# A change to a kernel

A Trainium2 kernel in raw Bass. Each change is traced through the code before it is run; then its result is given, and at the end why.

## The inputs

From the reference program:

~~~python
D_MODEL = 1024
BATCH = 1
SEQ = 256
DEPTH = 2
HEAD_DIM = 64
NSA_HEADS = 6
NSA_KV_GROUPS = 2
NSA_REP = NSA_HEADS // NSA_KV_GROUPS
N_BRANCH = 3
CMP_LEN = 32
CMP_STRIDE = 16
CMP_HIDDEN = 2 * HEAD_DIM
SEL_BLOCK = 64
SEL_TOP_N = 16
WINDOW = 512
NSA_Q_BLOCK = 32
MLA_HEADS = 5
MLA_Q_RANK = 256
MLA_KV_RANK = 128
MLA_NOPE_DIM = 64
MLA_ROPE_DIM = 32
MLA_V_DIM = 64
ATTN_Q_BLOCK = 128
RET_HEADS = 5
RET_CHUNK = 128
ROPE_THETA = 500000.0
PARTIAL_ROPE_DIM = HEAD_DIM // 4
RET_THETA = 10000.0
D_FF = 4 * D_MODEL
NORM_EPS = 1e-6
NEG_INF = -1e30
FORCE_SCORE = 1e9
NSA_Q_W = NSA_HEADS * HEAD_DIM
NSA_KV_W = NSA_KV_GROUPS * HEAD_DIM
NSA_GATE_W = NSA_HEADS * N_BRANCH
MLA_OUT_W = MLA_HEADS * MLA_V_DIM
RET_W = RET_HEADS * HEAD_DIM
MIX_WIDTH = NSA_Q_W + MLA_OUT_W + RET_W
IN_SIZES = (NSA_Q_W, NSA_KV_W, NSA_KV_W, NSA_KV_W, NSA_KV_W, NSA_KV_W, NSA_KV_W, NSA_GATE_W,
            MLA_Q_RANK, MLA_KV_RANK, MLA_ROPE_DIM, RET_W, RET_W, RET_W, RET_W)
CTX_LEN = 256
def setup_inputs(seed=0):
    out = dict(first_inputs(seed))
    for name, value in second_inputs(seed + 1).items():
        if name != "x":
            out[name + "_2"] = value
    return out
def setup_inputs(seed=0):
    import zlib
    import numpy as np
    out = dict(_drawn_inputs(seed))
    spreads = {}
    factors = {'ln1_gain': 2.784,
     'cmp_pos_k': 8.0,
     'mla_q_norm': 8.0,
     'mla_kv_norm': 8.0,
     'ret_gn_gain': 6.633,
     'final_gain': 2.807,
     'ctx_2': 3.464,
     'ab_b_ada_2': 8.0,
     'ab_norm_g_2': 8.0,
     'ab_conv_b_2': 8.0,
     'ab_ln_g_2': 8.0,
     'ab_ln_b_2': 8.0,
     'ab_q_norm_g_2': 8.0,
     'ab_k_norm_g_2': 8.0,
     'cd_b_ada_2': 8.0,
     'cd_norm_g_2': 7.008,
     'cd_rpb_2': 8.0}
    for name, (base, spread) in spreads.items():
        noise = np.random.default_rng([zlib.crc32(name.encode()), seed]).standard_normal(out[name].shape)
        drawn = base * np.exp(spread * noise) if base else spread * noise
        out[name] = __import__('jax').numpy.asarray(drawn.astype(out[name].dtype))
    for name, factor in factors.items():
        out[name] = (out[name] * factor).astype(out[name].dtype)
    return out
~~~

## The kernel

This version passes the check below. Parts that the changes do not touch are left out, as marked.

~~~python
from contextlib import ExitStack, contextmanager
import numpy as np
import concourse.bass as bass
from concourse import mybir
F32 = mybir.dt.float32
F32R = mybir.dt.float32r
I32 = mybir.dt.int32
ALU = mybir.AluOpType
ACT = mybir.ActivationFunctionType
AX = mybir.AxisListType
P = 128
D = 1024
KC = D // P
SEQ = 256
TT = SEQ // P
DEPTH = 2
DFF = 4 * D
HD = 64
EPS = 1e-6
# ... lines 20 to 31 left out
BANK = 512
# ... lines 33 to 44 left out
CMP_LP = 16
ROPE_P, ROPE_M, ROPE_R = (0, 8), (8, 24), (24, 56)
ROPE_N = 56
AB_VAL0, AB_GATE0, AB_Q0, AB_K0, AB_V0, AB_Z0, AB_N = 0, 512, 1024, 1536, 1664, 1792, 2816
B_HEADS, B_KV = 8, 2
CONV_W, CONV_PAD = 31, 15
CD_F0, CD_Q0, CD_K0, CD_V0, CD_Z0, CD_N = 0, 512, 1024, 1536, 2048, 3072
D_HEADS, C_GROUPS = 8, 4
# ... lines 53 to 57 left out
ADA_AT = {("ada_turn", 0): (0, 0, 1), ("ada_small", 0): (0, 1, 1), ("ada_mix", 0): (0, 2, 1),
# ... lines 59 to 61 left out
COL_GROUPS, GROUP_COLS = 4, 32
# ... lines 63 to 71 left out
class InOrder:
    def __init__(self, engine, done):
        self.engine, self.done, self.n = engine, done, 0
    def __call__(self, instruction):
        self.n += 1
        instruction.then_inc(self.done, 1)
        self.engine.wait_ge(self.done, self.n)
def slab_plan():
    halves, first, first_part, n_parts = [], {}, {}, 0
# ... lines 81 to 83 left out
    for key, name, at, n in uses:
        first[key], first_part[key] = len(halves), n_parts
        if key in ADA_AT:
            kind, s0, n = ADA_AT[key]
# ... lines 88 to 104 left out
def build_program(nc, dram, out):
    plan, first, first_part = slab_plan()
    with ExitStack() as ctx:
        def sbuf(name, shape, dt=F32):
            return ctx.enter_context(nc.sbuf_tensor(name, shape, dt))
# ... lines 110 to 112 left out
        mixed = sbuf("mixed", [P, 4, D])
        ident = sbuf("ident", [P, P])
        sums = sbuf("sums", [P, 96])
        rstd = sbuf("rstd", [P, 64])
        minus_half = sbuf("minus_half", [P, 40])
        cond_t = sbuf("cond_t", [P, KC, 2])
        select = sbuf("select", [P, GROUP_COLS])
        ada_rows = sbuf("ada_rows", [P, 3 * D])
# ... lines 121 to 132 left out
        banks = ctx.enter_context(nc.psum_tensor("banks", [P, 8, BANK], F32))
        half_landed = [ctx.enter_context(nc.semaphore(f"half_landed{i}")) for i in range(SLOTS)]
        half_used = ctx.enter_context(nc.semaphore("half_used"))
# ... lines 136 to 147 left out
        def load_half(sp, i):
# ... lines 149 to 152 left out
            name, at, c0, width = plan[i]
# ... lines 154 to 166 left out
        def load_behind(sp, key, n_slabs, halves=2):
            for i in range(first[key], first[key] + halves * n_slabs):
                load_half(sp, i + SLOTS)
# ... lines 170 to 228 left out
        def multiply(dst, left, right, first_one, last_one, shares_bank=False):
# ... lines 230 to 234 left out
        def adapt_products(pe, key, j, bank, signal=True):
            for h in range(2):
                i = first[key] + 2 * j + h
                w = ring[:, i % SLOTS, :].rearrange("p (k n) -> p k n", k=KC // 2)
                half_here(pe, i)
                for kk in range(KC // 2):
                    rows = slice(kk * GROUP_COLS, (kk + 1) * GROUP_COLS)
                    mm = nc.tensor.matmul(banks[rows, bank, :], cond_pad[:, h * (KC // 2) + kk, :], w[:, kk, :],
                                          start=(h == 0), stop=(h == 1))
                if signal:
                    mm.then_inc(half_used, 1)
        def keep_adapted(act, key, j, bank, rows):
            act.wait_ge(half_used, first[key] + 2 * j + 2)
            return nc.scalar.copy(rows, banks[:, bank, :])
# ... lines 249 to 253 left out
        def add_biases(kind, s, turned, n=1):
# ... lines 255 to 262 left out
        def keep_busy(bank, n):
            for _ in range(n):
                nc.tensor.matmul(banks[:, bank, 0:P], ident[:], ident[:], start=True, stop=True)
# ... lines 266 to 272 left out
        def stage(*names):
            n_stages[0] += 1
            sems = [nc.alloc_semaphore(f"{n}_{n_stages[0]}") for n in names]
            if of_stage_ahead[0]:
                nc.clear_and_free_semaphores(of_stage_ahead[0])
            of_stage_ahead[0] = sems
            yield sems
        def accumulate(dst, pairs):
            n = len(pairs)
            for i, (lhsT, rhs) in enumerate(pairs):
                mm = nc.tensor.matmul(dst, lhsT, rhs, start=(i == 0), stop=(i == n - 1))
            return mm
        NORM_SIGNALS = ("squares_summed", "norm_step", "norm_rstd", "scaled", "scaled_too", "x_turned", "norm_high",
                        "norm_whole", "norm_low")
        def norm_programs(signals, hidden, tiles, scales, shifts=None, spare=None, load_rest=None, power=None, zeros=None,
# ... lines 288 to 291 left out
            width = T * P
# ... lines 293 to 297 left out
            def turned(c):
# ... lines 299 to 402 left out
        def multiply_slab(pe, key, s, hidden, width, tiles, norm=None, behind=None, tile_done=None):
# ... lines 404 to 422 left out
        def multiply_features(pe, key, s, hidden, tokens, here=None, bank0=None):
# ... lines 424 to 442 left out
        def tile_here(engine, key, s, i, tiles, tile_done):
            if i < len(tiles) - 1:
                engine.wait_ge(tile_done, i + 1)
            else:
                products_done(engine, key, s)
        def products_done(engine, key, s):
            engine.wait_ge(part_used, first_part[key] + 4 * (s + 1))
        VARIANCE = 6
        rstd_rows, turn_row = ada_rows[:, 2 * D:2 * D + BANK], ada_rows[:, 2 * D + BANK:3 * D]
        late_row = rstd_rows
        def transpose_groups(groups, burst, behind=None):
            key, burst_bank, rows, kept_key, kept_rows = burst
            n_kept = ADA_AT[kept_key][2]
# ... lines 456 to 463 stand in the diff
                    if behind is not None:
                        behind(sp)
                @block.tensor
                def _(pe):
                    for g, (blocks, _) in enumerate(groups):
                        if g >= 8:
                            pe.wait_ge((copied0, copied1)[g % 2], (g - 8) // 2 + 1)
                        for j, src in enumerate(blocks):
# ... lines 472 to 484 stand in the diff
                                              rstd[:, 48 + t:49 + t].broadcast_to([P, P]), ident[:], start=True, stop=True)
                    mm.then_inc(spread_ready, 1)
                @block.gpsimd
                def _(pool):
                    pool.wait_ge(variance_ready, 1)
# ... lines 490 to 503 stand in the diff
                def _(act):
                    for g, (_, copies) in enumerate(groups):
                        if g % 2 == 1:
                            act.wait_ge(turned, g + 1)
                            for copy in copies:
                                last = copy(nc.scalar, banks[:, g % 8, :])
                            last.then_inc(copied1, 1)
                    keep_adapted(act, key, 0, burst_bank, rows)
                    act.wait_ge(spread_ready, 1)
                    nc.scalar.copy(rstd_rows, banks[:, SPREAD, :])
        def copy_out(engine, dst, src, scale=None, bias=None):
# ... lines 515 to 523 left out
        def ctx_rows(signals, c0=2, known=False):
            row_sums, row_rstd = sums[:, c0:c0 + 2], rstd[:, c0:c0 + 2]
            ctx_summed, ctx_step, ctx_rstd, ctx_scaled, ctx_scaled_too = signals
            def on_gpsimd(pool):
# ... lines 528 to 530 left out
                nc.gpsimd.tensor_tensor(row_rstd, row_rstd, minus_half[:, 2:4], ALU.pow).then_inc(ctx_rstd, 1)
# ... lines 532 to 552 left out
        def ctx_chunks(signals, hidden, at, scale, shift, spare):
# ... lines 554 to 568 left out
            def lows(dve):
                for c in range(KC + 1):
# ... lines 571 to 577 left out
                    if c >= 1:
                        dve.wait_ge(ctx_whole, c)
                        nc.vector.tensor_tensor(lo[:, c - 1, at:at + SEQ], spare[:, (c - 1) % 2, :],
                                                hi[:, c - 1, at:at + SEQ].bitcast(F32),
                                                ALU.subtract).then_inc(ctx_low, 1)
# ... lines 583 to 586 left out
        def project_features(key, hidden, fgT, qT, kT, v_rows, silu_z, fourier_y, tables, load_bias, mask_bias, norm_of,
                             ctx_norm):
            F, Q, K, V, Z = 0, 1, 2, 3, 4
            own, both = (0, 1), (0, 1, 2, 3)
            wf, dft_c, dft_t = tables
            channels = mixed[:, 0:2, :].rearrange("p a (g t n) -> p (a g) t n", g=2, t=TT)
# ... lines 593 to 626 left out
                def _(pool):
                    right = slice(BANK, 2 * BANK)
                    for t in (2, 3):
                        nc.gpsimd.tensor_tensor(x[:, t, right], mixed[:, t, right], x[:, t, right],
                                                ALU.add).then_inc(ctx_added, 1)
                    norm["gpsimd"](pool)
                    rows["gpsimd"](pool)
# ... lines 634 to 752 left out
        def out_project(key, turned_y, tiles, gates=None, ctx_hidden=None, spare=None, attended=None, own_squares=None):
            beside = ctx_hidden is not None
            own_means, own_start, own_root = sums[:, 0:4], sums[:, 4:6], rstd[:, 0:TT]
            if attended is not None:
                gated_y, silu_z = attended
            y_hi, y_lo = turned_y
            ROWS_BANK = (4, 5, 2, 3)
            with stage("own_added", "own_squared", "own_step", "own_rstd", "gated", "tile_done", "turned_here", "gate_done", "high_ready",
# ... lines 761 to 766 left out
                def rows_turned(g):
                    return banks[:, ROWS_BANK[g], :].rearrange("p (k s) -> p k s", k=2)
                @block.sync
                def _(sp):
                    load_behind(sp, key, 2)
                    if attended is not None:
                        load_behind(sp, "cd_late", 1)
# ... lines 774 to 835 left out
                def _(pool):
                    if own_squares is not None:
                        step = InOrder(pool, own_step)
                        pool.wait_ge(own_squared, 2)
                        step(nc.gpsimd.tensor_scalar(own_start, own_means[:, 0:2], 1.0, EPS, ALU.mult, ALU.add))
                        for t in range(TT):
                            each = own_root[:, t:t + 1]
                            pool.wait_ge(own_squared, 2 + t + 1)
                            step(nc.gpsimd.tensor_tensor(each, own_means[:, 2 + t:3 + t], own_start[:, t:t + 1], ALU.add))
                            nc.gpsimd.tensor_tensor(each, each, minus_half[:, 0:1], ALU.pow).then_inc(own_rstd, 1)
# ... lines 846 to 912 left out
        def attend(units, buffers, aside=None, aside_scalar=None):
            probs, probsT, nmax, total, inverse = buffers
            n_units = len(units)
            S, T, O = 0, 4, 6
# ... lines 917 to 1041 left out
        def attend_turned(units, buffers, finish_vector, finish_scalar):
# ... lines 1043 to 1045 left out
            S, T = 0, 4
# ... lines 1047 to 1171 left out
        def attend_by_feature(units, probs, probsT, finals, gate_chunk, aside, aside_scalar, next_key):
# ... lines 1173 to 1175 left out
            S, T = 0, 4
# ... lines 1177 to 1275 left out
                def _(pool):
                    for w in range(n_units):
                        if on_pool(w):
                            pool.wait_ge(inverted, w + 1)
                            for r, (_, _, c0, n, _, _) in enumerate(units[w]["rows"]):
                                here = probs[w % HELD][:, c0:c0 + n]
                                last = nc.gpsimd.tensor_tensor(
                                    here, here, inverse[:, w % SUMS, r:r + 1].broadcast_to([P, n]), ALU.mult)
                            last.then_inc(scaled_pool, 1)
# ... lines 1285 to 1317 left out
        def rope_steps(dve, step, v, cos, sin, half, temps):
            T, H = v.shape[1], v.shape[2]
# ... lines 1320 to 1333 left out
        def first_block(share_hidden):
            with ExitStack() as local:
                def sb(name, shape, dt=F32):
                    return local.enter_context(nc.sbuf_tensor(name, shape, dt))
# ... lines 1338 to 1345 left out
                flat = sb("flat", [P, 2, CMP_LP, GROUP_COLS])
# ... lines 1347 to 1411 left out
                    def _(sp):
                        sp.dma_start(ident[:], dram["ident"]).then_inc(ident_here, 16)
                        for t in range(TT):
                            sp.dma_start(x[:, t, :], dram["x"][:, t, :]).then_inc(x_tile_here[t], 16)
                        sp.dma_start(feats[:], dram["feats"]).then_inc(feats_here, 16)
                    @block.gpsimd
                    def _(pool):
                        nc.gpsimd.memset(flat[:], 0.0).then_inc(zeros_here, 1)
                        nc.gpsimd.memset(minus_half[:], -0.5)
                        nc.gpsimd.memset(kcT[:], 0.0)
                        nc.gpsimd.memset(rpb_rows[:], 0.0)
                        nc.gpsimd.memset(cond_pad, 0.0).then_inc(padded, 1)
# ... lines 1424 to 1496 left out
        def scope(layer):
            with ExitStack() as local:
                yield lambda name, shape, dt=F32: local.enter_context(nc.sbuf_tensor(f"{name}_{layer}", shape, dt))
# ... lines 1500 to 1526 left out
                def _(sp):
                    norm["sync"](sp)
                    sp.dma_start(gn_gain[:], dram["gn_gain"][layer:layer + 1, :].broadcast_to([P, RET_H * HD])
                                 ).then_inc(gain_here, 16)
                    load_behind(sp, key, n_slabs)
                    sp.wait_ge(gain_here, 16)
                    sp.wait_ge(loaded, n_loaded[0])
                @block.tensor
                def _(pe):
                    norm["tensor"](pe)
                    for s in range(n_slabs):
                        if s >= 2:
                            pe.wait_ge(evacuated, s - 1)
                        multiply_slab(pe, key, s, hidden, widths[s], (0, 1), norm,
                                      tile_done=tile_done if s == n_slabs - 1 else None)
                    keep_busy(7, 3)
# ... lines 1543 to 1575 left out
                def _(pool):
                    norm["gpsimd"](pool)
                    step = InOrder(pool, pool_step)
                    pool.wait_ge(sums_ready, 1)
                    step(nc.gpsimd.tensor_scalar(rstd[:, 0:4], sums[:, 0:4], EPS, None, ALU.add))
                    nc.gpsimd.tensor_tensor(rstd[:, 0:4], rstd[:, 0:4], minus_half[:, 0:4], ALU.pow).then_inc(rstd_ready, 1)
# ... lines 1582 to 1685 left out
                def _(sp):
                    for i in range(first["ada_turn", layer], first["ada_mix", layer]):
                        load_half(sp, i + SLOTS)
# ... lines 1689 to 1894 left out
                def _(sp):
                    load_behind(sp, ada_key, 1)
                    if layer == 0:
                        load_const(sp, x[:, TT:2 * TT, :], dram["ctx"])
# ... lines 1899 to 1995 left out
                def _(act):
                    act.wait_ge(shifted, 1)
                    nc.scalar.activation(p, s, ACT.Exp).then_inc(exp_ready, 1)
                    keep_adapted(act, ada_key, 0, ADA, adapted(2)).then_inc(kept, 1)
                    act.wait_ge(ret_values, RET_H)
                    for t in range(TT):
                        nc.scalar.activation(sq[:, t, :], retained(t), ACT.Square).then_inc(squared, 1)
                    for g, (_, copies) in enumerate(groups):
                        act.wait_ge(heads_turned, g + 1)
                        for copy in copies:
                            last = copy(nc.scalar, banks[:, HEADS[g % 3], :])
                        last.then_inc(heads_copied, 1)
                @block.gpsimd
                def _(pool):
                    step = InOrder(pool, pool_step)
                    pool.wait_ge(sums_ready, TT)
                    step(nc.gpsimd.tensor_scalar(rstd[:, 0:NR], kept_sums, 1.0 / HD, EPS, ALU.mult, ALU.add))
                    nc.gpsimd.tensor_tensor(rstd[:, 0:NR], rstd[:, 0:NR], minus_half[:, 0:NR],
                                            ALU.pow).then_inc(rstd_ready, 1)
        def feed_forward(layer, sb2, hidden, norm_of, ctx_hidden):
# ... lines 2016 to 2028 left out
            with stage("relu_ready", "square_ready", "high_ready", "u_ready", "tile_done", "weights_here", "weights_half",
# ... lines 2030 to 2072 left out
                def _(pe):
# ... lines 2074 to 2091 left out
                    def down(i, g):
                        pe.wait_ge(u_ready, g + 1)
                        for q in range(4):
                            pe.wait_ge(part_ready, first_part[key] + 4 * i + q + 1)
                            wh, wl = [w.rearrange("p k n -> p (k n)") for w in part(key, 4 * i + q)]
                            for t in range(TT):
                                tok = slice(t * P, (t + 1) * P)
# ... lines 2099 to 2246 left out
        def project_and_norm(key, turned_y, tiles, gate, gain, squares, last_chunk):
# ... lines 2248 to 2250 left out
            with stage("gain_here", "gated", "added", "tile_done", "squared", "pool_step", "rstd_ready", "gained",
# ... lines 2252 to 2256 left out
                def _(sp):
                    sp.dma_start(gain, dram["final_norm_g"].broadcast_to([P, D])).then_inc(gain_here, 16)
                    load_behind(sp, key, 2)
                    for t in tiles:
                        sp.wait_ge(left_normed, t + 1)
                        sp.wait_ge(right_normed, t + 1)
                        sp.dma_start(out[0, t * P:(t + 1) * P, :], finished[:, t, :]).then_inc(stored, 16)
                    sp.wait_ge(stored, 16 * TT)
                @block.tensor
                def _(pe):
                    def here(pe, q):
                        if q == 3:
                            pe.wait_ge(y_low, 1)
                    for s in range(2):
                        multiply_slab(pe, key, s, turned_y, BANK, tiles, norm={"before_pair": here},
                                      tile_done=tile_done if s else None)
                @block.scalar
                def _(act):
# ... lines 2275 to 2278 left out
                    for s in range(2):
                        for t in tiles:
                            act.wait_ge(added, 2 * s + t + 1)
                            nc.scalar.activation(squares[:, 2 * s + t, :], x[:, t, s * BANK:(s + 1) * BANK], ACT.Square, scale=D ** -0.5,
                                                 accum_out=means[:, 2 * s + t:2 * s + t + 1]).then_inc(squared, 1)
                    for t in tiles:
                        act.wait_ge(gained, 2 + t + 1)
                        act.wait_ge(rstd_ready, t + 1)
                        half = finished[:, t, BANK:2 * BANK]
                        nc.scalar.activation(half, half, ACT.Copy, scale=here[:, t:t + 1]).then_inc(right_normed, 1)
                @block.gpsimd
                def _(pool):
                    step = InOrder(pool, pool_step)
                    pool.wait_ge(squared, 2)
                    step(nc.gpsimd.tensor_scalar(start, means[:, 0:2], 1.0, EPS, ALU.mult, ALU.add))
                    for t in tiles:
                        each = here[:, t:t + 1]
                        pool.wait_ge(squared, 2 + t + 1)
                        step(nc.gpsimd.tensor_tensor(each, means[:, 2 + t:3 + t], start[:, t:t + 1], ALU.add))
                        nc.gpsimd.tensor_tensor(each, each, minus_half[:, 0:1], ALU.pow).then_inc(rstd_ready, 1)
                @block.vector
                def _(dve):
# ... lines 2301 to 2308 left out
                    def gain_it(s, i, t):
                        cols = slice(s * BANK, (s + 1) * BANK)
                        dve.wait_ge(added, 2 * s + i + 1)
                        nc.vector.tensor_tensor(finished[:, t, cols], x[:, t, cols], gain[:, cols],
                                                ALU.mult).then_inc(gained, 1)
# ... lines 2314 to 2330 left out
                    for i, t in enumerate(tiles):
                        dve.wait_ge(rstd_ready, t + 1)
                        half = finished[:, t, 0:BANK]
                        nc.vector.tensor_scalar(half, half, here[:, t:t + 1], None, ALU.mult).then_inc(left_normed, 1)
        def second_block(shared_hidden, free_shared):
            with ExitStack() as local:
                def sb(name, shape, dt=F32):
                    return local.enter_context(nc.sbuf_tensor(name, shape, dt))
# ... lines 2339 to 2342 left out
                sc = [[scales[:, kind, v, :] for v in range(2)] for kind in range(2)]
                sh = [[ada[:, kind, 0:8, v] for v in range(2)] for kind in range(2)]
                with scope("ab") as sb2:
# ... lines 2346 to 2350 left out
                    gained = sb2("gained_axial", [P, 2, 4, TT, HD // 2])
                    gain_cols = sb2("gain_cols", [P, 8])
                    ln_cols = sb2("ln_cols", [P, 16])
                    silu_z = [proj[:, c // 2, AB_Z0 + c % 2 * BANK:AB_Z0 + (c % 2 + 1) * BANK] for c in range(KC)]
                    conv_y = mixed[:, :, 0:BANK]
                    with scope("ab") as sb3:
                        conv_w = sb3("conv_w", [P, 4, CONV_W + 1])[:, :, 0:CONV_W]
# ... lines 2358 to 2367 stand in the diff
                                        lambda engine, bank, i=i: copy_out(engine, hT[:, i, SEQ:2 * SEQ],
                                                                           bank[:, SEQ:2 * SEQ],
                                                                           scale=gain_cols[:, i // 4:i // 4 + 1])])
                                      for i in range(5)], ("cd_turn", 5, turn_row, "cd_heads", proj[:, 0:2, 0:BANK]),
                                     scatter_bias)
                    units = []
                    for g in range(B_KV):
                        pairs = [(i, kv) for i in (2 * g, 2 * g + 1) for kv in range(B_KV)]
                        vs = [[proj[:, t, AB_V0 + kv * HD:AB_V0 + (kv + 1) * HD] for t in range(4)]
                              for kv in range(B_KV)]
# ... lines 2378 to 2392 left out
                    with scope("ab_attend") as sb3:
# ... lines 2394 to 2423 left out
                        def finish_conv_scalar(vector_step, scalar_step):
                            yield
                            for c in range(4):
                                nc.scalar.wait_ge(vector_step, c + 1)
                                nc.scalar.activation(tanh_y[:, c, :], conv_y[:, c, :], ACT.Tanh,
                                                     scale=ln_cols[:, 8 + c:9 + c],
                                                     bias=ln_cols[:, 12 + c:13 + c]).then_inc(scalar_step, 1)
                                yield
                            yield from (None,) * 3
                            for c in range(4):
                                nc.scalar.wait_ge(vector_step, 4 + 3 * (c + 1))
                                nc.scalar.copy(y_hi[:, c, :], conv_y[:, c, :]).then_inc(scalar_step, 1)
# ... lines 2436 to 2444 left out
                own = (0, 1)
                with scope("cd") as sb2:
                    y_fourier, y_attend = (mixed[:, i, :].rearrange("p (f s) -> p f s", s=SEQ) for i in (3, 0))
                    qT, silu_z = sb2("qT", [P, D_HEADS // 2, SEQ]), sb2("silu_z", [P, KC, SEQ])
# ... lines 2449 to 2545 left out
        def convolved(c):
            return mixed[:, c, 0:SEQ]
# ... lines 2548 to 2556 stand in the diff
            n_taps = 4 * CONV_W
            H = B_HEADS + B_KV
            HEADS_A_PART = 8
# ... lines 2560 to 2569 stand in the diff
                norm = norm_programs(signals, hidden, *norm_of, spare=spare)
                @block.sync
                def _(sp):
                    sp.dma_start(conv_w, dram["conv_w"]).then_inc(weights_here, 16)
                    sp.dma_start(head_gains[:], dram["rows"][:, 2 * BANK:2 * BANK + 2 * HD].broadcast_to([P, 2 * HD])
# ... lines 2575 to 2579 left out
                                     allow_slow_non_contiguous=True).then_inc(tables_here, 16)
                    sp.dma_start(ln_cols[:, 0:8], dram["rows"][0, 0:2 * BANK].rearrange("(c p) -> p c", p=P),
                                 allow_slow_non_contiguous=True).then_inc(ln_here, 16)
# ... lines 2583 to 2588 stand in the diff
                    norm["gpsimd"](pool)
                    zero_pads(uT, zeroed)
                    step = InOrder(pool, pool_step)
                    pool.wait_ge(tables_here, 96)
                    for kind in range(2):
                        g1, g2 = (head_gains[:, kind * HD + h * HD // 2:kind * HD + (h + 1) * HD // 2].unsqueeze(1)
                                  .broadcast_to([P, TT, HD // 2]) for h in range(2))
                        for i, (table, gain) in enumerate(((0, g1), (1, g2), (0, g2), (1, g1))):
                            nc.gpsimd.tensor_tensor(gained[:, kind, i, :, :], axial[:, table, :, :], gain, ALU.mult)
                    pool.wait_ge(sums_ready, 4 * H)
# ... lines 2599 to 2605 stand in the diff
                        pe.wait_ge(part_ready, first_part[key] + 4 * KV + q + 1)
                        wh, wl = part(key, 4 * KV + q)
                        for kk in range(2):
                            k = 2 * q + kk
                            for t in tiles:
                                cols = slice(t * P, (t + 1) * P)
# ... lines 2612 to 2619 left out
                def multiply_last_gates(pe):
                    hi, lo = hidden
                    s = KV + 2
                    for q in range(4):
                        pe.wait_ge(part_ready, first_part[key] + 4 * s + q + 1)
                        wh, wl = part(key, 4 * s + q)
                        for f in range(2):
                            for kk in range(2):
                                k = 2 * q + kk
                                cols = slice(f * P, (f + 1) * P)
                                mm = multiply(banks[:, Z_BANK[6 + f], :], (wh[:, kk, cols], wl[:, kk, cols]),
                                              (hi[:, k, :], lo[:, k, :]), k == 0, k == KC - 1)
                            if q == 3 and f == 0:
# ... lines 2633 to 2646 stand in the diff
                    multiply_features(pe, key, 0, hidden, SEQ, norm["before_pair"])
                    multiply_features(pe, key, 1, hidden, SEQ)
                    pe.wait_ge(glu_ready, 1)
# ... lines 2650 to 2657 left out
                def _(act):
# ... lines 2659 to 2670 left out
                    for q in range(4 * n_slabs):
# ... lines 2672 to 2674 left out
                        if q == 13:
                            products_done(act, key, Q)
                            for t in tiles:
                                nc.scalar.copy(proj[:, t, AB_Q0:AB_Q0 + BANK], banks[:, t, :]).then_inc(evacuated, 1)
# ... lines 2679 to 2694 left out
                        for i in range(max(n0, 0), min(n0 + HEADS_A_PART, 4 * H)):
                            n = squares_in_order[i]
                            c0 = AB_Q0 + n % H * HD
                            nc.scalar.activation(squares[:], proj[:, n // H, c0:c0 + HD], ACT.Square,
# ... lines 2699 to 2704 stand in the diff
                        nc.scalar.activation(mixed[:, c, BANK:2 * BANK], conv_y[:, c, :],
                                             ACT.Square).then_inc(squared, 1)
                    act.wait_ge(chunk_done, 1)
# ... lines 2708 to 2713 stand in the diff
                    norm["vector"](dve, lambda pair: split_lo(dve, key, 1) if pair == 0 else None)
                    def gate(s):
                        dve.wait_ge(tanh_ready, s + 1)
# ... lines 2717 to 2721 left out
                    def gate_z(n):
                        dve.wait_ge(z_tanh, n + 1)
                        nc.vector.scalar_tensor_tensor(out=silu_z[n],
# ... lines 2725 to 2730 stand in the diff
                    taps = convolution_taps(uT, convolved, conv_w, conv_b, tap_done, glu_ready)
                    for q in range(4 * n_slabs):
                        split_own(split_lo, dve, key, q)
# ... lines 2734 to 2739 left out
                        if q == 12:
                            dve.wait_ge(ln_here, 16)
                            nc.vector.tensor_scalar(ln_cols[:, 8:16], ln_cols[:, 0:8], 0.5, None, ALU.mult)
                        if q == 17:
# ... lines 2744 to 2755 stand in the diff
                    nc.vector.scalar_tensor_tensor(out=conv_y[:, :, SEQ:2 * SEQ], in0=ctx, scalar=2.0 / BANK,
                                                   in1=ada_rows[:, 2 * D:3 * D].rearrange("p (c s) -> p c s", c=4),
                                                   op0=ALU.mult, op1=ALU.add).then_inc(centred, 1)
                    nc.vector.scalar_tensor_tensor(out=conv_y[:, :, 0:SEQ], in0=own, scalar=2.0 / BANK,
                                                   in1=conv_y[:, :, 0:SEQ], op0=ALU.mult, op1=ALU.add).then_inc(centred, 1)
                    dve.wait_ge(squared, 2)
# ... lines 2762 to 2765 left out
        def scatter_bias(sp):
            sp.wait_ge(skew_here, 16)
# ... lines 2768 to 2816 stand in the diff
            for n in ("shared_hi", "shared_lo"):
                shared_hidden.append(right.enter_context(nc.sbuf_tensor(n, [P, KC, 2 * SEQ], F32R, side="right")))
# ... lines 2819 to 2888 left out
    tiles = lambda v: np.ascontiguousarray(np.asarray(v).reshape(-1, P, D).transpose(1, 0, 2))
# ... lines 2890 to 2910 left out
    for to, of in (("ab_ada", "ab_w_ada_2"), ("ab_out", "ab_w_out_2"), ("cd_ada", "cd_w_ada_2"),
                   ("cd_in", "cd_w_in_2"), ("cd_out", "cd_w_out_2")):
# ... lines 2913 to 2936 left out
~~~

## The check

Each version is built for the chip and then run in the instruction-level simulator with its race detector on. The run must end, and the outputs must be finite and agree with the reference within bounds. A version can fail by a data race, a semaphore race, a deadlock, NaN or inf, wrong values, a read of memory that it has not written, or a refusal by the build. The simulator fills memory that was never written with NaN and refuses most reads of bytes that still belong to an earlier tile. The race detector takes semaphore waits and drains, with what follows from them, as order. Queue order serves between TensorE's matmuls and transposes, except in the row-tile case below; on another engine it does not order a compute instruction's write after an earlier compute instruction's read, whatever the distance. It also counts as data races, when nothing orders them, two engines on one PSUM bank and 32-partition quadrant, reads included; two matmuls from different row tiles of one tiling mode into one bank and quadrant; and two Pool instructions in which different Q7 cores both read or both write the same 16 partitions, the cores being counted from each operand's start partition. A wait on an engine's compute instruction covers its earlier compute instructions. Most reads of SBUF or PSUM bytes last written under another tensor's name are refused, padding included.

## Change 1, to the kernel above

~~~diff
--- before.py
+++ after.py
@@ -456,8 +456,8 @@
             turned_rows = banks[:, VARIANCE, 64:64 + 16 * n_kept]
             here = rstd[:, 48:52]
             SPREAD = 7
-            with stage("turned", "copied0", "copied1", "variance_ready", "rows_turned", "rstd_ready", "spread_ready") as (
-                    turned, copied0, copied1, variance_ready, rows_turned, rstd_ready, spread_ready), nc.Block() as block:
+            with stage("turned", "copied0", "copied1", "variance_summed", "variance_ready", "rows_turned", "rstd_ready", "spread_ready") as (
+                    turned, copied0, copied1, variance_summed, variance_ready, rows_turned, rstd_ready, spread_ready), nc.Block() as block:
                 @block.sync
                 def _(sp):
                     load_behind(sp, key, 1)
@@ -472,13 +472,18 @@
                             w = src.shape[-1]
                             mm = nc.tensor.transpose(banks[0:w, g % 8, j * P:(j + 1) * P], src, ident[:])
                         mm.then_inc(turned, 1)
+                    for t in range(4):
+                        tok = slice(BANK + t * P, BANK + (t + 1) * P)
+                        mm = accumulate(banks[:, VARIANCE, 4 * t:4 * t + 4],
+                                        [(mixed[:, c, tok], minus_half[:, 0:4]) for c in range(2)])
+                    mm.then_inc(variance_summed, 1)
+                    if burst_bank < len(groups):
+                        pe.wait_ge((copied0, copied1)[burst_bank % 2], burst_bank // 2 + 1)
+                    adapt_products(pe, key, 0, burst_bank)
                     pe.wait_ge(variance_ready, 1)
                     for j in range(n_kept):
                         mm = turn_conditions(kept_rows[:, j, :], turned_rows[:, 16 * j:16 * (j + 1)])
                     mm.then_inc(rows_turned, 1)
-                    if burst_bank < len(groups):
-                        pe.wait_ge((copied0, copied1)[burst_bank % 2], burst_bank // 2 + 1)
-                    adapt_products(pe, key, 0, burst_bank)
                     pe.wait_ge(rstd_ready, 1)
                     for t in range(4):
                         mm = nc.tensor.matmul(banks[:, SPREAD, t * P:(t + 1) * P],
@@ -490,14 +495,15 @@
                     nc.gpsimd.tensor_tensor(here, here, minus_half[:, 0:4], ALU.pow).then_inc(rstd_ready, 1)
                 @block.vector
                 def _(dve):
-                    nc.vector.tensor_scalar(here, banks[:, VARIANCE, 0:16].rearrange("p (t n) -> p t n", n=4)[:, :, 0],
-                                            -2.0 / BANK, EPS, ALU.mult, ALU.add).then_inc(variance_ready, 1)
                     for g, (_, copies) in enumerate(groups):
                         if g % 2 == 0:
                             dve.wait_ge(turned, g + 1)
                             for copy in copies:
                                 last = copy(nc.vector, banks[:, g % 8, :])
                             last.then_inc(copied0, 1)
+                    dve.wait_ge(variance_summed, 1)
+                    nc.vector.tensor_scalar(here, banks[:, VARIANCE, 0:16].rearrange("p (t n) -> p t n", n=4)[:, :, 0],
+                                            -2.0 / BANK, EPS, ALU.mult, ALU.add).then_inc(variance_ready, 1)
                     dve.wait_ge(rows_turned, 1)
                     add_biases(1, ADA_AT[kept_key][1], turned_rows, n_kept)
                 @block.scalar
@@ -2358,10 +2364,8 @@
                         uT = sb3("uT", [P, 4, SEQ + 2 * CONV_PAD])
                         sb3("to_line_3", [P, 8])
                         project_and_convolve("ab_in", hidden, proj, uT, conv_w, conv_b, head_gains, axial, gained, gain_cols,
-                                             ln_cols, silu_z, conv_y, ((0, 1), [sc[0][0]], [sh[0][0]]))
-                    with scope("ab_heads") as sb3:
-                        prepare_axial_heads(proj, gained, sb3("four", [P, 4 * 640]),
-                                            proj[:, 0:2, 0:BANK])
+                                             ln_cols, silu_z, conv_y, proj[:, 0:2, 0:BANK],
+                                             ((0, 1), [sc[0][0]], [sh[0][0]]))
                     hT = sb2("heads_T", [P, 5, 2 * SEQ])
                     transpose_groups([([proj[:, t, AB_Q0 + i * P:AB_Q0 + (i + 1) * P] for t in range(4)],
                                        [lambda engine, bank, i=i: copy_out(engine, hT[:, i, 0:SEQ], bank[:, 0:SEQ]),
@@ -2548,9 +2552,11 @@
         def convolved_ctx(c):
             return ada_rows[:, 2 * D + c * SEQ:2 * D + (c + 1) * SEQ]
         def project_and_convolve(key, hidden, proj, uT, conv_w, conv_b, head_gains, axial, gained, gain_cols,
-                                 ln_cols, silu_z, conv_y, norm_of):
+                                 ln_cols, silu_z, conv_y, head_rows, norm_of):
             n_slabs = -(-AB_N // BANK)
             tiles = range(4)
+            HEAD_SLABS = ADA_AT["cd_heads"][2]
+            tap_sums = proj[:, 0, 0:BANK]
             Q, KV, N_KV = 2, 3, 2 * B_KV * HD
             Z_BANK = (6, 7, 0, 1, 2, 3, 4, 5)
             MEAN = 6
@@ -2560,10 +2566,10 @@
             squares_in_order = [t * H + h for heads in (range(B_HEADS), range(B_HEADS, H)) for t in range(4) for h in heads]
             with stage("evacuated", "tanh_ready", "glu_ready", "zeroed", "tap_done", "weights_here", "weights_half",
                        "tables_here", "sums_ready", "pool_step", "z_tanh", "z_ready", "mean_ready", "ln_here", "centred",
-                       "squared", "chunk_done", *NORM_SIGNALS) as (
+                       "squared", "chunk_done", "taps_summed", "roots_ready", "own_scaled", "heads_step", *NORM_SIGNALS) as (
                     evacuated, tanh_ready, glu_ready, zeroed, tap_done, weights_here, weights_half,
                     tables_here, sums_ready, pool_step, z_tanh, z_ready, mean_ready, ln_here, centred, squared,
-                    chunk_done, *signals), \
+                    chunk_done, taps_summed, roots_ready, own_scaled, heads_step, *signals), \
                     nc.sbuf_tensor("ab_whole", [P, 2, SEQ], F32) as spare, \
                     nc.sbuf_tensor("ab_tanh", [P, 2 * SEQ], F32) as tanh, \
                     nc.sbuf_tensor("ab_squares", [P, HD], F32) as squares, nc.Block() as block:
@@ -2583,6 +2589,7 @@
                     for v in range(2):
                         sp.dma_start(gate_rows[:, v, :], gates_ab[v:v + 1, :].broadcast_to([P, D])).then_inc(tables_here, 16)
                     load_behind(sp, key, n_slabs)
+                    load_behind(sp, "cd_heads", HEAD_SLABS)
                     sp.wait_ge(tables_here, 96)
                 @block.gpsimd
                 def _(pool):
@@ -2599,7 +2606,9 @@
                     step(nc.gpsimd.tensor_scalar(rstd[:, 0:4 * H], sums[:, 0:4 * H], 1.0 / HD, EPS, ALU.mult, ALU.add))
                     step(nc.gpsimd.tensor_tensor(rstd[:, 0:4 * H], rstd[:, 0:4 * H], minus_half[:, 0:4 * H], ALU.pow))
                     q = rstd[:, 0:4 * H].rearrange("p (t h) -> p t h", t=4)[:, :, 0:B_HEADS]
-                    nc.gpsimd.tensor_scalar(q, q, -HD ** -0.5, None, ALU.mult)
+                    step(nc.gpsimd.tensor_scalar(q, q, -HD ** -0.5, None, ALU.mult))
+                    pool.sem_inc(roots_ready, 1)
+                    scale_own_heads(nc.gpsimd, proj).then_inc(own_scaled, 1)
                 def multiply_keys_and_gates(pe):
                     hi, lo = hidden
                     for q in range(4):
@@ -2633,14 +2642,14 @@
                                 mm.then_inc(chunk_done, 1)
                         mm.then_inc(part_used, 1)
                         if q == 1:
-                            pe.wait_ge(tap_done, n_taps)
+                            pe.wait_ge(taps_summed, 2)
                             pe.wait_ge(z_ready, 1)
-                            for half, source in enumerate((convolved, convolved_ctx)):
-                                mm = accumulate(banks[:, MEAN, half * SEQ:(half + 1) * SEQ],
-                                                [(minus_half[:, 0:1].broadcast_to([P, P]), source(c)) for c in range(4)])
-                            mm.then_inc(mean_ready, 1)
+                            nc.tensor.matmul(banks[:, MEAN, :], minus_half[:, 0:1].broadcast_to([P, P]), tap_sums,
+                                             start=True, stop=True).then_inc(mean_ready, 1)
                     pe.wait_ge(z_ready, 6)
-                    keep_busy(0, 7)
+                    pe.wait_ge(half_used, first["cd_heads"])
+                    for j in range(HEAD_SLABS):
+                        adapt_products(pe, "cd_heads", j, j)
                 @block.tensor
                 def _(pe):
                     norm["tensor"](pe)
@@ -2699,6 +2708,8 @@
                                                  accum_out=sums[:, n:n + 1]).then_inc(sums_ready, 1)
                             act.wait_ge(sums_ready, i + 1)
                     split_ahead(split_hi, act, key)
+                    act.wait_ge(roots_ready, 1)
+                    scale_context_heads(proj)
                     act.wait_ge(centred, 2)
                     for half in range(2):
                         c = slice(2 * half, 2 * half + 2)
@@ -2708,6 +2719,8 @@
                     find_z_tanh(6)
                     products_done(act, key, KV + 2)
                     find_z_tanh(7)
+                    for j in range(HEAD_SLABS):
+                        keep_adapted(act, "cd_heads", j, j, head_rows[:, j, :])
                 @block.vector
                 def _(dve):
                     split_lo(dve, key, 0)
@@ -2725,6 +2738,9 @@
                                                        in0=(tanh[:], spare[:].rearrange("p a s -> p (a s)"))[n % 2],
                                                        scalar=1.0, in1=banks[:, Z_BANK[n], :], op0=ALU.add,
                                                        op1=ALU.mult).then_inc(z_ready, 1)
+                    def sum_taps(channels, half):
+                        nc.vector.tensor_reduce(tap_sums[:, half * SEQ:(half + 1) * SEQ], channels, AX.X,
+                                                ALU.add).then_inc(taps_summed, 1)
                     dve.wait_ge(weights_here, 16)
                     nc.vector.tensor_scalar(conv_w, conv_w, 0.5, None, ALU.mult).then_inc(weights_half, 1)
                     dve.wait_ge(weights_half, 1)
@@ -2744,12 +2760,17 @@
                             for n in range(2):
                                 gate_z(n)
                         if q == 21:
+                            dve.wait_ge(tap_done, n_taps)
+                            sum_taps(ada_rows[:, 2 * D:3 * D].rearrange("p (c s) -> p s c", c=4), 1)
+                            sum_taps(mixed[:, :, 0:SEQ].rearrange("p c s -> p s c"), 0)
                             for n in range(2, 6):
                                 gate_z(n)
                         if q >= 6:
                             advance(taps, 4 if q < 8 else (10 if q != 9 else 8) if q < 4 * (n_slabs - 1) else 1)
                     advance(taps)
                     split_ahead(split_lo, dve, key)
+                    dve.wait_ge(own_scaled, 1)
+                    rotate_own_heads(dve, proj, gained, heads_step)
                     dve.wait_ge(mean_ready, 1)
                     own, ctx = (banks[:, MEAN, half * SEQ:(half + 1) * SEQ].unsqueeze(1).broadcast_to([P, 4, SEQ])
                                 for half in range(2))
@@ -2768,49 +2789,35 @@
             sp.dma_start(skew.rearrange("h r (n c) -> (h r) n c", c=2 * GRID_W),
                          rpb_rows[:].unsqueeze(1).broadcast_to([D_HEADS * N_DR, GRID_W, 2 * GRID_W])
                          ).then_inc(skew_here, 16)
-        def prepare_axial_heads(proj, gained, flat, cd_rows):
-            H = B_HEADS + B_KV
-            qk = proj[:, :, AB_Q0:AB_Q0 + H * HD].rearrange("p t (h d) -> p t h d", h=H)
-            temps = [flat[:, i * 640:(i + 1) * 640] for i in range(4)]
-            SLABS = 2
-            with stage("dve_step") as (dve_step,), nc.Block() as block:
-                @block.sync
-                def _(sp):
-                    load_behind(sp, "cd_heads", SLABS)
-                @block.tensor
-                def _(pe):
-                    for j in range(SLABS):
-                        adapt_products(pe, "cd_heads", j, j)
-                    for t in range(4):
-                        tok = slice(BANK + t * P, BANK + (t + 1) * P)
-                        accumulate(banks[:, VARIANCE, 4 * t:4 * t + 4],
-                                   [(mixed[:, c, tok], minus_half[:, 0:4]) for c in range(2)])
-                @block.scalar
-                def _(act):
-                    for t in range(TT, 4):
-                        for h in range(H):
-                            nc.scalar.activation(qk[:, t, h, :], qk[:, t, h, :], ACT.Copy,
-                                                 scale=rstd[:, t * H + h:t * H + h + 1])
-                    for j in range(SLABS):
-                        keep_adapted(act, "cd_heads", j, j, cd_rows[:, j, :])
-                @block.vector
-                def _(dve):
-                    step = InOrder(dve, dve_step)
-                    own = slice(0, TT)
-                    per_head = rstd[:, 0:TT * H].rearrange("p (t h) -> p t h", t=TT).unsqueeze(3).broadcast_to(
-                        [P, TT, H, HD])
-                    step(nc.vector.tensor_tensor(qk[:, own, :, :], qk[:, own, :, :], per_head, ALU.mult))
-                    half = HD // 2
-                    x1, x2 = qk[:, own, :, 0:half], qk[:, own, :, half:HD]
-                    c1, s2, c2, s1 = [w[:, 0:TT * H * half].rearrange("p (t h d) -> p t h d", t=TT, h=H) for w in temps]
-                    for i, (dst, src) in enumerate(((c1, x1), (s2, x2), (c2, x2), (s1, x1))):
-                        for kind, heads in ((0, slice(0, B_HEADS)), (1, slice(B_HEADS, H))):
-                            table = gained[:, kind, i, :, :].unsqueeze(2).broadcast_to(
-                                [P, TT, heads.stop - heads.start, half])
-                            last = nc.vector.tensor_tensor(dst[:, :, heads, :], src[:, :, heads, :], table, ALU.mult)
-                    step(last)
-                    nc.vector.tensor_tensor(x1, c1, s2, ALU.subtract)
-                    nc.vector.tensor_tensor(x2, c2, s1, ALU.add)
+        HEADS = B_HEADS + B_KV
+        def heads_of(proj, tiles):
+            return proj[:, tiles, AB_Q0:AB_Q0 + HEADS * HD].rearrange("p t (h d) -> p t h d", h=HEADS)
+        def scale_own_heads(engine, proj):
+            here = heads_of(proj, slice(0, TT))
+            per_head = rstd[:, 0:TT * HEADS].rearrange("p (t h) -> p t h", t=TT).unsqueeze(3).broadcast_to(
+                [P, TT, HEADS, HD])
+            return engine.tensor_tensor(here, here, per_head, ALU.mult)
+        def scale_context_heads(proj):
+            for t in range(TT, 4):
+                for h in range(HEADS):
+                    here = proj[:, t, AB_Q0 + h * HD:AB_Q0 + (h + 1) * HD]
+                    nc.scalar.activation(here, here, ACT.Copy, scale=rstd[:, t * HEADS + h:t * HEADS + h + 1])
+        def rotate_own_heads(dve, proj, gained, heads_step):
+            half = HD // 2
+            width = HEADS * half
+            own = heads_of(proj, slice(0, TT))
+            x1, x2 = own[:, :, :, 0:half], own[:, :, :, half:HD]
+            c1, s2, c2, s1 = [room.rearrange("p t (h d) -> p t h d", h=HEADS) for room in (
+                proj[:, 2:4, 0:width], proj[:, 2:4, width:2 * width], proj[:, 2:4, 2 * width:3 * width],
+                proj[:, 0:2, BANK:BANK + width])]
+            for i, (dst, src) in enumerate(((c1, x1), (s2, x2), (c2, x2), (s1, x1))):
+                for kind, heads in ((0, slice(0, B_HEADS)), (1, slice(B_HEADS, HEADS))):
+                    table = gained[:, kind, i, :, :].unsqueeze(2).broadcast_to([P, TT, heads.stop - heads.start, half])
+                    nc.vector.tensor_tensor(dst[:, :, heads, :], src[:, :, heads, :], table,
+                                            ALU.mult).then_inc(heads_step, 1)
+            dve.wait_ge(heads_step, 8)
+            nc.vector.tensor_tensor(x1, c1, s2, ALU.subtract)
+            nc.vector.tensor_tensor(x2, c2, s1, ALU.add)
         right, shared_hidden = ctx.enter_context(ExitStack()), []
         def share_hidden():
             right.enter_context(nc.sbuf_tensor("to_line_right", [P, 24], F32, side="right"))
~~~

### Trace

1. Hunks in order.
- `transpose_groups`: new semaphore `variance_summed`. PE now sums the variance into bank 6, then runs `adapt_products` on `burst_bank`, then waits `variance_ready`. DVE reads the variance after its copies.
- `second_block`: `head_rows` = `proj[:, 0:2, 0:BANK]` is passed in; the `ab_heads` scope and its buffer `four` go.
- `project_and_convolve`: `tap_sums` = `proj[:, 0, 0:512]`, and semaphores `taps_summed`, `roots_ready`, `own_scaled`, `heads_step`.
- SP: `load_behind` of `cd_heads`. Pool: stepped q scaling, `sem_inc`, own-head scaling.
- PE: one mean matmul on `tap_sums`, then a `half_used` wait and `adapt_products` into banks 0 and 1 instead of `keep_busy`.
- ACT: context heads scaled, `keep_adapted` at the end. DVE: `sum_taps`, `rotate_own_heads`.
- The helper block is removed and four helpers take its place.

2. Variance in `transpose_groups`. There are five groups, so transposes fill banks 0..4, the burst goes to 5, variance to 6 and SPREAD to 7. For t=0..3 PE writes columns 4t..4t+3 of bank 6 as complete two-matmul groups, each with `start` on its first. Does a later start spoil an earlier group? The Trainium skill's PSUM page says `first_mm` clears bits and not data, and each earlier group is already closed. DVE reads after `dve.wait_ge(variance_summed, 1)`. PE next touches bank 6 (columns 64 up) only after `pe.wait_ge(variance_ready, 1)`, so the two engines never meet there.

3. Can PE and DVE wait in a circle in that block? DVE copies g=0, 2, 4 and waits `turned` 1, 3, 5, all issued by PE before the variance matmuls. PE then waits for `variance_ready`, which needs only those copies and `variance_summed`. `burst_bank < len(groups)` is 5 < 5, false. ACT's `keep_adapted` needs `half_used`, which PE raises earlier than before. Pool's pow and the SPREAD matmul keep their waits. No circle.

4. Mean by sums. Old: minus_half times four chunks, accumulated, half 0 own and half 1 context. New: `sum_taps(ada_rows..., 1)` reads "p (c s) -> p s c" with c=4, s=256, reduced over c to [P,256], written to columns 256..511. The own sum from `mixed[:, :, 0:SEQ]` goes to 0..255. One 512-wide fp32 matmul gives -0.5 times the sum, and `2.0 / BANK` turns it into minus the mean over 512 channels. The halves agree with `half * SEQ` in the readers. 512 fp32 values fill exactly one bank.

5. Does DVE at q=21 wait on its own later taps? n_taps = 4*31 = 124. n_slabs = 6, so q runs 0..23. Steps advanced before q=21: q=6,7 give 8; q=8 gives 10; q=9 gives 8; q=10..19 give 100; q=20 gives 1: 127 in all. If one step issues one tap, all 124 are issued before `dve.wait_ge(tap_done, n_taps)`. The body of `convolution_taps` is left out, so extra empty steps, more than three of them, cannot be excluded. The printed counts leave the wait satisfiable.

6. Order around `tap_sums`. DVE writes both halves, PE waits `taps_summed` 2, reads, and raises `mean_ready`. DVE overwrites `conv_y[:, :, 0:SEQ]`, which it had read in `sum_taps`; queue order alone would not order that write after the read. The chain `taps_summed` → PE → `mean_ready` → DVE orders it. ACT's `keep_adapted` j=0 overwrites `proj[:, 0, 0:512]`; it waits `half_used` at first+2, raised by PE matmuls later than the mean matmul. Closed.

7. Banks 0 and 1. `Z_BANK` is (6,7,0,1,2,3,4,5), so gates 2 and 3 sit there. `pe.wait_ge(z_ready, 6)` means gates 0..5 are through DVE, each having waited on its `z_tanh` from ACT. Gates 6 and 7 are in banks 4 and 5, the mean in 6. Bank 1 is new compared with `keep_busy(0, 7)`, and the same wait covers it.

8. Could `half_used` be met by mixed increments? Splits elsewhere may raise it, with those bodies left out. PE first waits `pe.wait_ge(half_used, first["cd_heads"])`, so every earlier half is counted before PE adds its own. `keep_adapted` then waits first+2 and first+4. SP's `load_behind(sp, "cd_heads", HEAD_SLABS)` follows the ab_in loads; the later loads need counts PE raises in this same block without waiting for anything after the current loads. The removed sync block took this very call with it, so nothing is loaded twice. `HEAD_SLABS` comes from `ADA_AT`, whose line is left out; the former constant was 2 and `head_rows` has two rows.

9. Pool roots. The q scaling is now `step`, so its completion is waited for before `pool.sem_inc(roots_ready, 1)`. A sequencer increment is no completion signal for an in-flight instruction, but the preceding wait leaves none. ACT then reads `rstd` for tiles 2 and 3. `scale_own_heads` reads `rstd` after the same wait. It overwrites `proj` tiles 0 and 1 at 1024..1663: ACT's squares read them, and `sums_ready` 4*H = 40 covers those reads. All operands are SBUF, legal for GpSimd, with three free dimensions.

10. ACT context heads. ACT writes in place what its squares read. Is that write ordered after the read? `act.wait_ge(sums_ready, i + 1)` follows every square, through i=39. Pool works on tiles 0 and 1 and ACT on 2 and 3, so they are disjoint.

11. DVE rotation. width = 10*32 = 320. c1, s2, c2 take columns 0..959 of tiles 2 and 3; s1 takes 512..831 of tiles 0 and 1. None meets `tap_sums`/`head_rows` (0..511 of tiles 0, 1), Q/K (1024 up) or `silu_z` (1792 up). Value and gate slabs go through `multiply_features`, and no printed line stores them in these columns; left-out lines may. Each scratch cell is written before it is read: heads 0..7 and 8..9 for four buffers make eight increments, met by `dve.wait_ge(heads_step, 8)`. That wait also orders the in-place x1 and x2 writes after their reads. `dve.wait_ge(own_scaled, 1)` covers Pool's scaling and its earlier `gained` products.

12. Whole-block cycle. ACT needs `roots_ready`, which needs ACT's 40 squares issued earlier. DVE needs `own_scaled`, then `mean_ready`. PE reaches the mean at its last-gate q=1 after DVE's `sum_taps` at q=21, which precede those waits in the DVE stream. ACT waits `centred` only after scaling. PE's final wait needs gates 2..5, also from q=21. No cycle. The deleted `four` lowers space use.

13. The forecast is a pass. The riskiest new access is ACT's write of `head_rows` over `tap_sums`, closed by the `half_used` wait in `keep_adapted`; the remaining doubts are the unseen step count of the taps and unseen users of the scratch columns.

Verdict before the run: it passes the check (chance of passing: 82 in 100).

### Result

The version passed the check. It also gave the right result on a Trainium2 chip.

## Why change 1 passed

A near version failed with a semaphore race:

~~~text
SemaphoreRace: PE (I-8931) increments semaphore 105:half_used from 134 to 135 and is not ordered after SP (I-8257)'s wait for it >= 134, which can be met by DVE (I-9544) (incremented it to 134) and also by this update: on hardware the wait may pass after either.
~~~

From that version to this one:

~~~diff
--- before.py
+++ after.py
@@ -2648,4 +2648,5 @@
                                              start=True, stop=True).then_inc(mean_ready, 1)
                     pe.wait_ge(z_ready, 6)
+                    pe.wait_ge(half_used, first["cd_heads"])
                     for j in range(HEAD_SLABS):
                         adapt_products(pe, "cd_heads", j, j)
~~~

The easiest place to break was the move of `adapt_products(pe, "cd_heads", j, j)` into the projection block, where PE and DVE both raise `half_used`. DVE's increments there release the last input halves. PE's own adapt increments used to come in a separate block, which the end of the projection block likely kept behind DVE's.

The line `pe.wait_ge(half_used, first["cd_heads"])` restores that order: PE adds nothing until every earlier half is counted.

The near version lacks exactly this line. Its message names PE's increment from 134 to 135, SP's wait for >= 134, and DVE's increment to 134. Without the line, PE's increment could stand in for DVE's missing one. `first["cd_heads"]` is likely 134; its value is not printed. The preceding `pe.wait_ge(z_ready, 6)` was already there, so it did not order the two.

The check lists a semaphore race as a failure, and the rule behind the message is this: a wait that one increment can meet, and also another that is ordered neither after the wait nor after the increments that the wait counted, is such a race, because hardware may pass the wait after either. An actual wrong result on a chip from the near version is not run.

The other new accesses hold by, among others, `variance_summed`, `taps_summed`, `mean_ready`, the `half_used` waits in `keep_adapted`, `roots_ready`, `own_scaled` and the eight increments behind `dve.wait_ge(heads_step, 8)`.

The trace in hindsight. Step 8 decided it: it asked whether `half_used` could be met by mixed increments and closed that with the added wait, the one line in which the near version differs.

Step 12 has a slip: it calls the wait for gates 2..5 PE's final wait, but `pe.wait_ge(half_used, first["cd_heads"])` follows it, and that wait needs the earlier halves to be counted. The pass shows that this makes no cycle. Recounted: 8 + 10 + 8 + 100 + 1 = 127 advances before q=21, against 124 taps; 40 squares; 8 rotation products.

Step 5 rested on the unprinted body of `convolution_taps`, step 8 on unprinted splits, load waits and the `ADA_AT` line, and step 11 on unprinted users of the scratch columns. For this program the pass settles all three doubts: the tap wait is met, the loads do not deadlock, and no unseen access spoils the scratch. Step 13 ranked the `head_rows` write as the riskiest access, while the near failure lay in the counter of step 8.

To carry over. When work that increments a shared counting semaphore moves into a block where another engine still increments it, check that the moved increments are ordered after each existing wait or after the increments that it counts, for example by a wait for the full earlier count, so that no existing wait can be met by the wrong increment.
